# A change to a kernel

A Trainium2 kernel in Tile. Each change is traced through the code before it is run; then its result is given, and at the end why.

## The inputs

From the reference program:

~~~python
D_MODEL = 1024
BATCH = 1
SEQ = 1024
DEPTH = 2
MIX_WIDTH = D_MODEL
CONV_CH = MIX_WIDTH // 2
CONV_WIDTH = 31
SG_CH = MIX_WIDTH - CONV_CH
SG_HEADS = 4
SG_HEAD_DIM = SG_CH // SG_HEADS
SG_CHUNK = 128
IN_AB = 2 * CONV_CH + 2 * SG_CH
DIFF_HEAD_DIM = 64
DIFF_HEADS = D_MODEL // (2 * DIFF_HEAD_DIM)
Q_BLOCK = 128
N_BUCKETS = 32
MAX_DISTANCE = 128
D_FF = 4 * D_MODEL
N_EVEN = (DEPTH + 1) // 2
N_ODD = DEPTH // 2
RMS_EPS = 1e-6
LN_EPS = 1e-5
SUBLN_EPS = 1e-5
kernel_name = "hybrid_conv_gmlp_diffattn_adaln_encoder"
_drawn_inputs = setup_inputs
def setup_inputs(seed: int = 0) -> dict:
    key = jax.random.key(seed)
    ks = iter(jax.random.split(key, 40))
    nrm = lambda shape, s: jax.random.normal(next(ks), shape, jnp.float32) * s
    gain = lambda shape: 1.0 + nrm(shape, 0.02)
    D = D_MODEL
    return {
        "x": nrm((BATCH, SEQ, D), 1.0),
        "c": nrm((BATCH, D), 1.0),
        "mix_norm_g": gain((DEPTH, D)),
        "mix_mod_w": nrm((DEPTH, D, 3 * D), 0.5 * D ** -0.5),
        "mix_mod_b": nrm((DEPTH, 3 * D), 0.02),
        "ab_w_in": nrm((N_EVEN, D, IN_AB), D ** -0.5),
        "conv_w": nrm((N_EVEN, CONV_WIDTH, CONV_CH), CONV_WIDTH ** -0.5),
        "conv_b": nrm((N_EVEN, CONV_CH), 0.02),
        "conv_ln_g": gain((N_EVEN, CONV_CH)),
        "conv_ln_b": nrm((N_EVEN, CONV_CH), 0.02),
        "sg_ln_g": gain((N_EVEN, SG_CH)),
        "sg_ln_b": nrm((N_EVEN, SG_CH), 0.02),
        "sg_w": nrm((N_EVEN, SG_HEADS, SG_CHUNK, SG_CHUNK), SG_CHUNK ** -0.5),
        "sg_b": nrm((N_EVEN, SG_HEADS, SG_CHUNK), 0.02),
        "ab_w_out": nrm((N_EVEN, MIX_WIDTH, D), MIX_WIDTH ** -0.5),
        "attn_w_qkv": nrm((N_ODD, D, 3 * D), D ** -0.5),
        "lam_q1": nrm((N_ODD, DIFF_HEAD_DIM), 0.1),
        "lam_k1": nrm((N_ODD, DIFF_HEAD_DIM), 0.1),
        "lam_q2": nrm((N_ODD, DIFF_HEAD_DIM), 0.1),
        "lam_k2": nrm((N_ODD, DIFF_HEAD_DIM), 0.1),
        "subln_g": gain((N_ODD, 2 * DIFF_HEAD_DIM)),
        "attn_w_out": nrm((N_ODD, D, D), D ** -0.5),
        "rel_bias_table": nrm((N_BUCKETS, DIFF_HEADS), 0.2),
        "mlp_norm_g": gain((DEPTH, D)),
        "mlp_mod_w": nrm((DEPTH, D, 3 * D), 0.5 * D ** -0.5),
        "mlp_mod_b": nrm((DEPTH, 3 * D), 0.02),
        "mlp_w1": nrm((DEPTH, D, D_FF), D ** -0.5),
        "mlp_w2": nrm((DEPTH, D_FF, D), D_FF ** -0.5),
        "final_norm_g": gain((D,)),
    }
def setup_inputs(seed=0):
    import zlib
    import numpy as np
    out = dict(_drawn_inputs(seed))
    spreads = {}
    factors = {'mix_norm_g': 8.0,
     'conv_b': 64.0,
     'conv_ln_g': 64.0,
     'conv_ln_b': 64.0,
     'sg_ln_g': 8.0,
     'sg_ln_b': 8.0,
     'sg_b': 8.0,
     'lam_q1': 3.654,
     'lam_q2': 5.672,
     'lam_k2': 4.53,
     'subln_g': 64.0,
     'rel_bias_table': 28.517,
     'mlp_norm_g': 4.735,
     'final_norm_g': 7.55}
    for name, (base, spread) in spreads.items():
        noise = np.random.default_rng([zlib.crc32(name.encode()), seed]).standard_normal(out[name].shape)
        drawn = base * np.exp(spread * noise) if base else spread * noise
        out[name] = __import__('jax').numpy.asarray(drawn.astype(out[name].dtype))
    for name, factor in factors.items():
        out[name] = (out[name] * factor).astype(out[name].dtype)
    return out
~~~

## The kernel

This version passes the check below. Parts that the changes do not touch are left out, as marked.

~~~python
import math
from contextlib import ExitStack
import numpy as np
import concourse.bass as bass
import concourse.tile as tile
from concourse import mybir
from concourse._compat import with_exitstack
F32 = mybir.dt.float32
F32R = mybir.dt.float32r
AF = mybir.ActivationFunctionType
ALU = mybir.AluOpType
SB = bass.MemoryType.SB
PSUM = bass.MemoryType.PSUM
DRAM = bass.MemoryType.DRAM
P = 128
D = 1024
T = 1024
KT = D // P
C = 512
NC = T // C
H = 8
FF = 4096
NPH = 4
LAM_INIT = 0.8 - 0.6 * math.exp(-0.3)
RMS_EPS = 1e-6
LN_EPS = 1e-5
SUB_EPS = 1e-5
TAPS = 31
PAD = TAPS // 2
DVE_TAPS = 21
V_MIXG, V_MLPG, V_FING = 0, 16, 32
V_MODB = 40
V_CW = V_MODB + 96
V_CB = V_CW + 124
V_CLG, V_CLB = V_CB + 4, V_CB + 8
V_SLG, V_SLB = V_CB + 12, V_CB + 16
V_SUB = V_CB + 20
NV = V_SUB + 1
@with_exitstack
def trunk(ctx: ExitStack, tc: tile.TileContext, t_in, out):
    nc = tc.nc
    dve, act, pool, pe, sp = nc.vector, nc.scalar, nc.gpsimd, nc.tensor, nc.sync
    def f32(ap):
        return ap.bitcast(F32)
    def opened(**kw):
        return tc.tile_pool(reuse_waits="tile", **kw)
    const = ctx.enter_context(tc.tile_pool(name="const", bufs=1))
    dram = ctx.enter_context(tc.tile_pool(name="dram", bufs=1, space=DRAM))
    wp = ctx.enter_context(tc.tile_pool(name="wp", bufs=3))
    hp = ctx.enter_context(tc.tile_pool(name="hp", bufs=1))
    tmp = ctx.enter_context(tc.tile_pool(name="tmp", bufs=1))
    small = ctx.enter_context(tc.tile_pool(name="small", bufs=6))
    NOSYNC = mybir.DependencyInfo(mybir.DependencyClass.NoSync, mybir.DependencyReason.DATA)
    vec = const.tile([P, NV], F32, name="vec")
    mod = const.tile([P, 96], F32, name="mod")
    gA = const.tile([P, 32], F32, name="gA")
    ident = const.tile([P, P], F32, name="ident")
    ones_r = const.tile([P, P], F32R, name="ones_r")
    one = tmp.tile([P, P], F32, name="one", tag="sq", bufs=2)
# ... lines 60 to 62 left out
    eps_r = const.tile([P, 1], F32, name="eps_r")
    eps_l = const.tile([P, 1], F32, name="eps_l")
    pool.memset(eps_r, RMS_EPS)
    pool.memset(eps_l, LN_EPS)
    def load(dst, src):
        sp.dma_start(out=dst, in_=src)
    psb = []
    def bank():
        return psb[-1].tile([P, C], F32, name="ps", tag="mm")
    later = []
    def soon(fn, tiles=2):
        later.append([tiles, fn])
    def tick(n=1):
        for e in later:
            e[0] -= n
        while later and later[0][0] < 0:
            later.pop(0)[1]()
    def prep(src, own=None):
        raw = wp.tile([P, D], F32, name="raw", tag="raw", bufs=3)
        load(raw, src)
        hi = (own or wp).tile([P, D], F32R, name="whi", tag="whi", bufs=1 if own else 3)
        lo = (own or wp).tile([P, D], F32R, name="wlo", tag="wlo", bufs=1 if own else 3)
        act.copy(out=hi, in_=raw)
        pool.tensor_tensor(out=lo, in0=raw, in1=f32(hi), op=ALU.subtract)
        return hi, lo
    class Stream:
        def __init__(self, srcs, ahead=2):
            self.srcs, self.ahead, self.got, self.n = srcs, ahead, {}, 0
        def get(self, i):
            while self.n < min(len(self.srcs), i + 1 + self.ahead):
                self.got[self.n] = prep(self.srcs[self.n])
                self.n += 1
            return self.got[i]
    newest = [None]
    def mm3(ps, wh, wl, ah, al, first, last, resumed=False):
        pe.matmul(ps, wh, ah, start=first, stop=False, skip_group_check=resumed)
        pe.matmul(ps, wh, al, start=False, stop=False, skip_group_check=resumed)
        newest[0] = pe.matmul(ps, wl, ah, start=False, stop=last, skip_group_check=resumed)
    def kcol(k):
        return slice(k * P, (k + 1) * P)
    condp = ExitStack()
    cond = condp.enter_context(tc.tile_pool(name="cond", bufs=1, side="right"))
    cact = cond.tile([P, D], F32, name="cact")
    load(cact, bass.AP(t_in["c"].tensor, t_in["c"].offset, [[0, P], [1, D]]))
    csig = wp.tile([P, D], F32, name="raw", tag="raw", bufs=3)
    act.activation(out=csig, in_=cact, func=AF.Sigmoid)
    dve.tensor_tensor(out=cact, in0=cact, in1=csig, op=ALU.mult)
    def mod_unit(d, n, on_dve, after=None):
        raw = cond.tile([P, D], F32, name="mraw", tag="mraw", bufs=2)
        load(raw, t_in["modw"][d, n])
        acc = mod[:, d * 24 + n:d * 24 + n + 1]
        if on_dve:
            i = dve.tensor_tensor_reduce(out=raw, in0=raw, in1=cact, op0=ALU.mult, op1=ALU.add,
                                         scale=1.0, scalar=0.0, accum_out=acc)
        else:
            i = pool.tensor_tensor(out=raw, in0=raw, in1=cact, op=ALU.mult)
            act.activation(out=raw, in_=raw, func=AF.Copy, accum_out=acc)
        if after is not None:
            tc.add_manual_dep(i.ins, after.ins.name, NOSYNC, reason="in the background")
    G_COL = [V_MIXG, V_MLPG, V_MIXG + 8, V_MLPG + 8]
    def mod_fin(d, n0, n1):
        cols = slice(d * 24 + n0, d * 24 + n1)
        vb = slice(V_MODB + d * 24 + n0, V_MODB + d * 24 + n1)
        dve.tensor_tensor(out=mod[:, cols], in0=mod[:, cols], in1=vec[:, vb], op=ALU.add)
        if 8 <= n0 < 16:
            a, b = n0 - 8, n1 - 8
            dve.scalar_tensor_tensor(out=gA[:, d * 8 + a:d * 8 + b], in0=mod[:, cols], scalar=1.0,
                                     in1=vec[:, G_COL[d] + a:G_COL[d] + b], op0=ALU.add, op1=ALU.mult)
    def shift(d, m):
        return mod[:, d * 24 + m:d * 24 + m + 1]
    def gate(d, m):
        return mod[:, d * 24 + 16 + m:d * 24 + 17 + m]
    def gcol(d, m):
        return gA[:, d * 8 + m:d * 8 + m + 1]
    def vcol(v):
        return vec[:, v:v + 1]
    background = []
    def bg(n=1):
        for _ in range(n):
            if background:
                background.pop(0)()
    def queue_mod(d, groups, after=None):
        for n0 in groups:
            for n in range(n0, n0 + 8):
                on_dve = d != 1 or n % 2 == 0
                background.append(lambda d=d, n=n, on_dve=on_dve: mod_unit(d, n, on_dve, after or newest[0]))
            background.append(lambda d=d, n0=n0: mod_fin(d, n0, n0 + 8))
    def pin(after):
        t = act.preload_act_table_set("natural_log_exp_and_others")
        tc.add_manual_dep(t.ins, after.ins.name, NOSYNC, reason="table load")
        return t
    def rstd_of(ps, n, eps_t, width=C, after=None):
        v = tmp.tile([P, C], F32, name="v", tag="ht", bufs=3)[:, :width]
        dve.tensor_scalar(out=v, in0=ps, scalar1=1.0 / n, scalar2=eps_t, op0=ALU.mult, op1=ALU.add)
        return newton(v, ps, 1.0 / n, eps_t, width, after)
    def newton(v, src, scale, bias, width=C, after=None):
        ln = tmp.tile([P, C], F32, name="ln", tag="ln")[:, :width]
# ... lines 160 to 163 left out
        r = tmp.tile([P, C], F32, name="r", tag="r", bufs=2)[:, :width]
# ... lines 165 to 170 left out
    class Norm:
        def __init__(self, on_pe=False):
            self.on_pe = on_pe
            self.s, self.n, self.rstd, self.last = {}, {}, {}, {}
        def add(self, c, xt, width=C):
            n = self.n[c] = self.n.get(c, 0) + 1
            sq = tmp.tile([P, C], F32, name="sq", tag="sq", bufs=2)[:, :width]
# ... lines 178 to 184 left out
            elif n == 2:
                ss = tmp.tile([P, C], F32, name="ss", tag="ss", bufs=2)[:, :width]
# ... lines 187 to 190 left out
        def fin(self, c, width=C, pinned=False):
            if not self.on_pe:
                ps = bank()[:, :width]
                self.last[c] = pe.matmul(ps, ones, self.s[c], start=True, stop=True)
                self.s[c] = ps
            self.rstd[c] = rstd_of(self.s[c], D, eps_r, width, self.last[c] if pinned else None)
        def h(self, c, m, xt, d):
            t = tmp.tile([P, C], F32, name="ht", tag="ht", bufs=3)
            dve.scalar_tensor_tensor(out=t, in0=xt, scalar=gcol(d, m), in1=self.rstd[c], op0=ALU.mult, op1=ALU.mult)
            if d % 2:
                hf = hp.tile([P, C], F32, name="hf", tag="h", bufs=32)
                act.activation(out=hf, in_=t, func=AF.Identity, bias=shift(d, m))
                return hf
            hh = hp.tile([P, C], F32R, name="hh", tag="h", bufs=32)
            hl = hp.tile([P, C], F32R, name="hl", tag="h", bufs=32)
            if m % 2 and d > 1:
                act.activation(out=t, in_=t, func=AF.Identity, bias=shift(d, m))
                act.copy(out=hh, in_=t)
# ... lines 209 to 213 left out
    def split(out_h, out_l, src, lo_eng=None):
        act.copy(out=out_h, in_=src)
        (lo_eng or dve).tensor_tensor(out=out_l, in0=src, in1=f32(out_h), op=ALU.subtract)
    def open_x():
        st = ExitStack()
        xp = st.enter_context(opened(name="xp", bufs=1, side="right"))
        return st, [[xp.tile([P, C], F32, name=f"x{m}_{c}") for c in range(NC)] for m in range(KT)]
# ... lines 221 to 225 left out
    def upd(ps, d, m, c, xin=None):
        xo = x[m][c]
        dve.scalar_tensor_tensor(out=xo, in0=ps, scalar=gate(d, m), in1=xo if xin is None else xin,
                                 op0=ALU.mult, op1=ALU.add)
    def gemm(ps, w, acts, ks, c, first=True, last=True):
        wh, wl = w
        for k in ks:
            mm3(ps, wh[:, kcol(k)], wl[:, kcol(k)], acts[k][c][0], acts[k][c][1],
                first and k == ks[0], last and k == ks[-1])
    ks8 = list(range(KT))
    def project(get_w, acts, order, d, dn, pinned=False, part=None):
# ... lines 237 to 259 left out
        for g in groups:
            w = [get_w(m) for m in g]
            for c in range(NC):
                if g[0] == 5 and c == 1:
                    for m in range(5):
                        nrm.add(1, x[m][1])
                for m, wm in zip(g, w):
                    tick()
                    ps = bank()
                    gemm(ps, wm, acts, order, c)
# ... lines 270 to 272 left out
                if g[0] == 5:
                    def ready(c=c):
                        nrm.fin(c, pinned=pinned and c == 0)
                        for m in range(KT):
                            hn[m][c] = nrm.h(c, m, x[m][c], dn)
                    soon(ready)
        return hn
    with opened(name="mix", bufs=1) as mp, opened(name="mixps", bufs=8, space=PSUM) as psum:
# ... lines 281 to 287 left out
        def stripes(name):
            return Stream([t_in[name][i] for i in range(4)], ahead=1)
# ... lines 290 to 303 left out
            def part(m, c, kk):
                ws = slice((kk % 2) * C + m * P, (kk % 2) * C + (m + 1) * P)
                mm3(gps[m][c], wh[:, ws], wl[:, ws], h[kk][c][0], h[kk][c][1], kk == 0, kk == KT - 1)
# ... lines 307 to 317 left out
        sgw = mp.tile([P, 512], F32, name="sgw")
        sgb = mp.tile([P, 4, P], F32, name="sgb")
# ... lines 320 to 323 left out
        tb = small.tile([32, H], F32, name="tb", tag="tb", bufs=1)
        load(tb, t_in["tbl"])
        oh = [mp.tile([32, T], F32, name="oh", tag="pr", bufs=2) for _ in range(2)]
# ... lines 327 to 329 left out
        def glu(i, c, pg, pv):
            if c == 0:
                a = mp.tile([P, T + 2 * PAD], F32, name="ap", tag="ap", bufs=4)
                pool.memset(a[:, 0:PAD], 0.0)
                pool.memset(a[:, PAD + T:], 0.0)
                padded.append(a)
            sg = tmp.tile([P, C], F32, name="sg", tag="ht", bufs=3)
            act.activation(out=sg, in_=pg, func=AF.Sigmoid)
            dve.tensor_tensor(out=padded[i][:, PAD + c * C:PAD + (c + 1) * C], in0=pv, in1=sg, op=ALU.mult)
# ... lines 339 to 341 left out
        tsp = dram.tile([H, 2048], F32, name="tsp")
        tsr = [dram.tile([P, 2048], F32, name=f"tsr{j}") for j in range(2)]
        for j in range(4):
# ... lines 345 to 347 left out
            trow = tmp.tile([H, C], F32, name="trow", tag="sq", bufs=2)
            act.activation(out=trow, in_=ps[0:H, :], func=AF.Copy, scale=-1.0)
            load(tsp[:, js], trow)
        lv = tmp.tile([P, 4, 64], F32, name="lv", tag="ss", bufs=2)
        load(lv.rearrange("p a b -> p (a b)"), bass.AP(t_in["lam"].tensor, t_in["lam"].offset, [[0, P], [1, 256]]))
        ls = small.tile([P, 2], F32, name="ls", tag="ls", bufs=1)
        nlam = const.tile([P, 1], F32, name="nlam")
# ... lines 355 to 359 left out
        subg = const.tile([P, 1], F32, name="subg")
# ... lines 361 to 382 left out
        mv = small.tile([P, 8, 2], F32, name="mv", tag="mv", bufs=1)
        vr = small.tile([P, 8], F32, name="vr", tag="vr", bufs=1)
        for t in range(8):
            g = mrp.tile([P, C], F32, name="vg", tag="vg", bufs=8)
            act.activation(out=g, in_=vps[t], func=AF.Gelu)
            st6 = small.tile([P, 6], F32, name="st6", tag="st6", bufs=2)
# ... lines 389 to 393 left out
        vv = small.tile([P, 8], F32, name="vv", tag="vv", bufs=1)
        vt = small.tile([P, 8], F32, name="vt", tag="vt", bufs=1)
# ... lines 396 to 409 left out
        def gating(g):
            for c in range(NC):
                pm = bank()
                for n in range(4):
                    pe.matmul(pm[:, n * P:(n + 1) * P], vg[c * 4 + n][:, g * P:(g + 1) * P],
                              sgw[:, g * P:(g + 1) * P], start=n == 0, stop=n == 3)
                tt = tmp.tile([P, C], F32, name="tt", tag="ht", bufs=3)
                dve.scalar_tensor_tensor(
                    out=tt.rearrange("p (n q) -> p n q", q=P), in0=pm.rearrange("p (n q) -> p n q", q=P),
                    scalar=vcol(V_SLG + g), in1=sgb[:, g:g + 1, :].broadcast_to([P, 4, P]),
                    op0=ALU.mult, op1=ALU.add)
                dve.tensor_tensor(out=zs[g][c], in0=zs[g][c], in1=tt, op=ALU.mult)
        for g in range(4):
            w = wu.get(g)
            us = []
            for c in range(NC):
                pu = bank()
                gemm(pu, w, h, ks8, c)
                u = mrp.tile([P, C], F32, name="u", tag="u", bufs=8)
# ... lines 429 to 436 left out
        def htile():
            return (hp.tile([P, C], F32R, name="zh", tag="h", bufs=32),
                    hp.tile([P, C], F32R, name="zl", tag="h", bufs=32))
# ... lines 440 to 449 left out
        def project_half(half, c, i):
            w = wu.get(4 + 4 * (1 - half) + i)
            for m in (2 * (i % 4), 2 * (i % 4) + 1):
                tick()
                ps = bank()
                for k in range(4):
                    ws = kcol((m % 2) * 4 + k)
                    mm3(ps, w[0][:, ws], w[1][:, ws], *z[4 * half + k][c], k == 0, k == 3)
                upd(ps, 0, m, c)
                if half == 0:
                    nrm.add(c, x[m][c])
# ... lines 461 to 463 left out
        for i in range(4):
            a = padded[i]
            a0 = mp.tile([P, T], F32, name="a0", tag="cv", bufs=6)
            a1 = mp.tile([P, T], F32, name="a1", tag="cv", bufs=6)
            def cw(w):
                return vcol(V_CW + w * 4 + i)
            act.activation(out=a1, in_=a[:, DVE_TAPS:DVE_TAPS + T], func=AF.Copy, scale=cw(DVE_TAPS))
            for w in range(DVE_TAPS + 1, TAPS):
                pr = mp.tile([P, T], F32, name="pr", tag="pr", bufs=2)
                act.activation(out=pr, in_=a[:, w:w + T], func=AF.Copy, scale=cw(w))
                conv_end = pool.tensor_tensor(out=a1, in0=a1, in1=pr, op=ALU.add)
            dve.tensor_scalar(out=a0, in0=a[:, 0:T], scalar1=cw(0), scalar2=vcol(V_CB + i), op0=ALU.mult, op1=ALU.add)
            for w in range(1, DVE_TAPS):
                dve.scalar_tensor_tensor(out=a0, in0=a[:, w:w + T], scalar=cw(w), in1=a0, op0=ALU.mult, op1=ALU.add)
            dve.tensor_tensor(out=a0, in0=a0, in1=a1, op=ALU.add)
            acc.append(a0)
        queue_mod(1, [8, 0], conv_end)
        queue_mod(1, [16])
        bg(18)
        rs = []
        for c in range(NC):
            cs = slice(c * C, (c + 1) * C)
            pmean = bank()
            for i in range(4):
                pe.matmul(pmean, ones, acc[i][:, cs], start=i == 0, stop=i == 3)
            pvar = bank()
            for i in range(4):
                y = acc[i][:, cs]
                dve.scalar_tensor_tensor(out=y, in0=pmean, scalar=-1.0 / 512, in1=y, op0=ALU.mult, op1=ALU.add)
                sq = tmp.tile([P, C], F32, name="sq", tag="sq", bufs=2)
                act.activation(out=sq, in_=y, func=AF.Square)
                last = pe.matmul(pvar, ones, sq, start=i == 0, stop=i == 3)
            rs.append(rstd_of(pvar, 512, eps_l, after=last if c == 0 else None))
        for c in range(NC):
            cs = slice(c * C, (c + 1) * C)
            for i in range(4):
                y = acc[i][:, cs]
                dve.tensor_tensor(out=y, in0=y, in1=rs[c], op=ALU.mult)
                sg = tmp.tile([P, C], F32, name="sg", tag="ht", bufs=3)
                act.activation(out=sg, in_=y, func=AF.Sigmoid, scale=vcol(V_CLG + i), bias=vcol(V_CLB + i))
                dve.tensor_scalar(out=y, in0=y, scalar1=vcol(V_CLG + i), scalar2=vcol(V_CLB + i),
                                  op0=ALU.mult, op1=ALU.add)
                dve.tensor_tensor(out=y, in0=y, in1=sg, op=ALU.mult)
                z[i][c] = htile()
                split(*z[i][c], y)
        for i in range(4):
            for c in range(NC):
                project_half(1, c, i)
        h = [[None] * NC for _ in range(KT)]
        for c, seq in ((0, (0, 1, 2, 3)), (1, (3, 2, 1, 4))):
            for i in seq:
                project_half(0, c, i)
            def ready(c=c):
                nrm.fin(c, pinned=c == 0)
                for m in range(KT):
                    h[m][c] = nrm.h(c, m, x[m][c], 1)
            soon(ready)
    UP = ("X1", "Z", "Y1", "X2", "Y2", "X3", "X4")
    DOWN = ("X1", "Y1", "X2", "Y2", "X3", "Z", "X4")
    LAST_USE = {"Y2": 0, "X3": 2, "X4": 3}
    def mlp(l, d, nxt):
        with opened(name="mlp", bufs=1) as mp, opened(name="mlpps", bufs=4, space=PSUM) as psum:
            psb.append(psum)
            nrm = Norm()
            f = [[hp.tile([P, C], F32, name="f", tag="h", bufs=32) for c in range(NC)] for m in range(KT)]
            tt = [mp.tile([P, C], F32, name=f"t{k}") for k in range(4)]
            raw = {}
            def fetch(g, q):
                if g == 2 * NPH:
                    return
                for u in range(2):
                    if q == 0 or (q, u) == (1, 0):
                        t = wp.tile([P, D], F32, name="raw", tag="raw", bufs=3)
                    else:
                        t = mp.tile([P, D], F32, name="raw", tag=f"raw{q}{u}")
                    load(t, t_in["wm"][l, g, q, u])
                    raw[g, q, u] = t
            def left(g, p, u):
                a11, a12, a21, a22 = (raw[g, q, u] for q in range(4))
                src = {"X1": a11, "Z": a12, "Y1": a21, "X2": a21, "Y2": a11, "X3": a21, "X4": a22}[p]
                eng = pool if g == 0 else dve
                if p == "Y1":
                    eng.tensor_tensor(out=a21, in0=a21, in1=a22, op=ALU.add)
                elif p == "X2":
                    eng.tensor_tensor(out=a21, in0=a21, in1=a11, op=ALU.subtract)
                elif p == "Y2":
                    eng.tensor_tensor(out=a11, in0=a12, in1=a21, op=ALU.subtract)
                elif p == "X3":
                    eng.tensor_tensor(out=a21, in0=a22, in1=a21, op=ALU.subtract)
                hi = wp.tile([P, D], F32R, name="whi", tag="whi", bufs=3)
                lo = wp.tile([P, D], F32R, name="wlo", tag="wlo", bufs=3)
                split(hi, lo, src, pool)
                return hi, lo
            def right(g, p, k, c1):
                b = h if g % 2 == 0 else f
                b11, b12, b21, b22 = b[k][c1], b[k][1 - c1], b[4 + k][c1], b[4 + k][1 - c1]
                t = tt[k] if g % 2 == 0 else b12
                hi = mp.tile([P, C], F32R, name="bhi", tag="b", bufs=12)
                lo = mp.tile([P, C], F32R, name="blo", tag="b", bufs=12)
                src = {"X1": b11, "Z": b21, "Y1": t, "X2": t, "Y2": b22, "X4": t}.get(p)
                if p == "Y1":
                    dve.tensor_tensor(out=t, in0=b12, in1=b11, op=ALU.subtract)
                elif p == "X2":
                    dve.tensor_tensor(out=t, in0=b22, in1=t, op=ALU.subtract)
                elif p == "X3":
                    src = tmp.tile([P, C], F32, name="t3", tag="ht", bufs=3)
                    dve.tensor_tensor(out=src, in0=t, in1=b11, op=ALU.subtract)
                elif p == "X4":
                    dve.tensor_tensor(out=t, in0=b21, in1=t, op=ALU.subtract)
                split(hi, lo, src)
                return hi, lo
            def relu2(t, src):
                dve.scalar_tensor_tensor(out=t, in0=src, scalar=0.0, in1=src, op0=ALU.max, op1=ALU.mult)
            def up_done(p, i, ps):
                (c11, c12), (c21, c22) = f[i], f[4 + i]
                if p in ("X1", "Y1", "X2"):
                    act.copy(out={"X1": c11, "Y1": c22, "X2": c12}[p], in_=ps)
                elif p == "X4":
                    act.activation(out=c21, in_=ps, func=AF.Relu)
                    act.activation(out=c21, in_=c21, func=AF.Square)
                else:
                    t = {"Z": c11, "Y2": c12, "X3": c22}[p]
                    dve.tensor_tensor(out=t, in0=ps, in1=t, op=ALU.add)
                    relu2(t, t)
            def down_done(p, i, ps, c1):
                m = i if p in ("X1", "Z", "X2", "Y2") else 4 + i
                c = c1 if p in ("X1", "Z", "X4") else 1 - c1
                dve.scalar_tensor_tensor(out=x[m][c], in0=ps, scalar=gate(d, m), in1=x[m][c],
                                         op0=ALU.mult, op1=ALU.add)
            steps = [(g, p) for g in range(2 * NPH) for p in (DOWN if g % 2 else UP)]
            def c1_of(g):
                return 1 if g == 2 * NPH - 1 else 0
            for q in range(4):
                fetch(0, q)
            lw = {(0, u): left(0, "X1", u) for u in range(2)}
            rw = {(0, k): right(0, "X1", k, 0) for k in range(4)}
            banks = {}
            for j, (g, p) in enumerate(steps):
                c1 = c1_of(g)
                if j == 1:
                    with tc.high_priority(offset=200):
                        tick(9)
                ahead = steps[j + 1] if j + 1 < len(steps) else None
                def prep_left(u):
                    if ahead:
                        lw[j + 1, u] = left(*ahead, u)
                        if u == 1:
                            gn, pn = ahead
                            if pn in LAST_USE:
                                fetch(gn + 1, LAST_USE[pn])
                            if pn == ("Z" if gn % 2 else "Y2"):
                                fetch(gn + 1, 1)
                def prep_right(k):
                    if ahead:
                        rw[j + 1, k] = right(*ahead, k, c1_of(ahead[0]))
                for u in range(2):
                    tick()
                    pair = (2 * u, 2 * u + 1)
                    if p in ("X1", "Y1", "Z"):
                        for i in pair:
                            banks[p[0], i] = psum.tile([P, C], F32, name="ps", tag="X" if p == "X1" else "mm")
                    for k in range(4):
                        for i in pair:
                            ws = slice((i % 2) * C + k * P, (i % 2) * C + (k + 1) * P)
                            wh, wl = lw[j, u]
                            mm3(banks[p[0], i], wh[:, ws], wl[:, ws], *rw[j, k],
                                k == 0 and p in ("X1", "Y1", "Z"), k == 3, p not in ("X1", "Y1", "Z"))
                        if k == 0:
                            prep_left(u)
                        elif k < 3:
                            prep_right(2 * u + k - 1)
                    for i in pair:
                        if g % 2 == 0:
                            up_done(p, i, banks[p[0], i])
                        else:
                            down_done(p, i, banks[p[0], i], c1)
                            if g == 2 * NPH - 1 and p in ("Y2", "X3", "Z", "X4"):
                                m = i if p in ("Y2", "Z") else 4 + i
                                c = 0 if p in ("Y2", "X3") else 1
                                nrm.add(c, x[m][c])
                if g == 2 * NPH - 1 and p in ("X3", "X4"):
                    soon(lambda c=0 if p == "X3" else 1: nxt(nrm, (c, None)))
                bg(2 if 1 < j < 7 else j > 6)
            if l == 1:
                tick(9)
    queue_mod(2, [8, 0, 16])
    queue_mod(3, [8, 0, 16])
    xsp = dram.tile([KT, NC, P, C], F32, name="xsp")
    def xs(m, sub):
        t = x[m][sub[0]]
        return t if sub[1] is None else t[:, sub[1] * 256:sub[1] * 256 + 256]
    def to_attn(nrm, sub):
        c = sub[0]
        nrm.fin(c)
        if c == 0:
            bg(100)
        for m in range(KT):
            h[m][c] = nrm.h(c, m, x[m][c], 2)
            load(xsp[m, c], x[m][c])
    to_attn.parts = ((0, None), (1, None))
    mlp(0, 1, to_attn)
    osp = dram.tile([H, 2, P, T], F32, name="osp")
    sed = dram.tile([H, NC, 4, P], F32, name="sed")
    ast = ctx.enter_context(ExitStack())
    ap = ast.enter_context(opened(name="at", bufs=1))
    atps = ctx.enter_context(ExitStack())
    psum = atps.enter_context(opened(name="atps", bufs=2, space=PSUM))
    psb.append(psum)
    if True:
        ws = Stream([t_in["wqkv"][m] for hd in range(H) for m in (8 + hd, hd, 16 + hd)], ahead=1)
        SC = -(64 ** -0.5)
        QUOTA = [(2, 5, 0, 0), (2, 5, 0, 0), (2, 3, 0, 0), (2, 4, 0, 0), (2, 3, 0, 0), (2, 4, 0, 0), (2, 3, 0, 0), (2, 4, 0, 0)]
        UNITS = (((0, 0), (1, 0), (2, 0), (0, 1), (1, 1), (2, 1)), ((0, 0), (0, 1), (1, 0), (2, 0), (1, 1), (2, 1)))
        def qkv(hd):
            K = [ap.tile([P, T], F32R, name=f"K{j}", tag="K", bufs=4) for j in range(2)]
            Vh = ap.tile([P, KT, P], F32R, name="Vh", tag="V", bufs=4)
            Vl = ap.tile([P, KT, P], F32R, name="Vl", tag="V", bufs=4)
            Q = [None] * NC
            res = (K, Q, Vh, Vl)
            yield res
            for which, c in UNITS[hd > 0]:
                cs = slice(c * C, (c + 1) * C)
                wh, wl = ws.get(3 * hd + which)
                tick()
                ps = bank()
                for k in range(KT):
                    mm3(ps, wh[:, kcol(k)], wl[:, kcol(k)], h[k][c][0], h[k][c][1], k == 0, k == KT - 1)
                    if k < KT - 1:
                        yield None
                with tc.high_priority(offset=300):
                    if which == 0:
                        act.copy(out=K[0][0:64, cs], in_=ps[0:64])
                        act.copy(out=K[1][64:128, cs], in_=ps[64:128])
                        dve.tensor_tensor(out=K[0][64:128, cs], in0=ps[0:64], in1=f32(K[0][0:64, cs]), op=ALU.subtract)
                        dve.tensor_tensor(out=K[1][0:64, cs], in0=ps[64:128], in1=f32(K[1][64:128, cs]), op=ALU.subtract)
                    elif which == 1:
                        qs = [ap.tile([P, C], F32R, name="Q", tag="Q", bufs=10) for _ in range(4)]
                        Q[c] = qs
                        act.activation(out=qs[0][0:64], in_=ps[0:64], func=AF.Copy, scale=SC)
                        act.activation(out=qs[2][64:128], in_=ps[64:128], func=AF.Copy, scale=SC)
                        dve.scalar_tensor_tensor(out=qs[1][0:64], in0=ps[0:64], scalar=SC, in1=f32(qs[0][0:64]),
                                                 op0=ALU.mult, op1=ALU.subtract)
                        dve.scalar_tensor_tensor(out=qs[3][64:128], in0=ps[64:128], scalar=SC, in1=f32(qs[2][64:128]),
                                                 op0=ALU.mult, op1=ALU.subtract)
                        for q in (0, 1):
                            load(f32(qs[q][64:128]), f32(qs[q][0:64]))
                            load(f32(qs[2 + q][0:64]), f32(qs[2 + q][64:128]))
                    else:
                        vT = tmp.tile([P, C], F32, name="vT", tag="ss", bufs=2)
                        act.copy(out=vT, in_=ps)
                        pt = bank()
                        for n in range(4):
                            pe.transpose(pt[:, n * P:(n + 1) * P], vT[:, n * P:(n + 1) * P], ident)
                        vs = slice(c * 4, c * 4 + 4)
                        split(Vh[:, vs, :].rearrange("p a b -> p (a b)"), Vl[:, vs, :].rearrange("p a b -> p (a b)"), pt)
                yield None
        class Head:
            def __init__(self, hd, K, Q, Vh, Vl):
                self.hd, self.K, self.Q, self.V = hd, K, Q, (Vh, Vl)
                self.B = apr.tile([P, 1920], F32, name="B", tag="B", bufs=2)
                src, rep = tsp[hd:hd + 1, :], tsr[hd % 2]
                load(rep, bass.AP(src.tensor, src.offset, [[0, P], [1, 2048]]))
                load(self.B, bass.AP(rep.tensor, rep.offset + 127, [[2047, P], [1, 1920]]))
            def softmax(self, qb, fill=None, between=0):
                c, qs = qb // 4, slice((qb % 4) * P, (qb % 4 + 1) * P)
                win = self.B[:, 896 - P * qb:896 - P * qb + T]
                E, s = [], small.tile([P, 2], F32, name="s", tag="s")
                for j in range(2):
                    if j and fill:
                        fill(between)
                    S = psum.tile([P, T], F32, name="S", tag="S", bufs=2)
                    for n in range(NC):
                        sl = slice(n * C, (n + 1) * C)
                        pe.matmul(S[:, sl], self.Q[c][2 * j][:, qs], self.K[j][:, sl], start=True, stop=False)
                        pe.matmul(S[:, sl], self.Q[c][2 * j + 1][:, qs], self.K[j][:, sl], start=False, stop=True)
                    L = apr.tile([P, T], F32, name="L", tag="E", bufs=4)
                    mn = small.tile([P, 1], F32, name="mn", tag="mn")
                    dve.tensor_tensor_reduce(out=L, in0=S, in1=win, op0=ALU.add, op1=ALU.min, scale=1.0,
                                             scalar=3e38, accum_out=mn)
                    act.activation(out=L, in_=L, func=AF.Exp, bias=mn, scale=-1.0, accum_out=s[:, j:j + 1])
                    E.append(L)
                if qb % 4 == 0:
                    self.se = small.tile([P, 4], F32, name="se", tag="se", bufs=3)
                r = small.tile([P, 1], F32, name="rs", tag="rs")
                dve.reciprocal(out=r, in_=s[:, 1:2])
                dve.scalar_tensor_tensor(out=r, in0=r, scalar=nlam, in1=s[:, 0:1], op0=ALU.mult, op1=ALU.mult)
                dve.scalar_tensor_tensor(out=E[0], in0=E[1], scalar=r, in1=E[0], op0=ALU.mult, op1=ALU.add)
                dve.scalar_tensor_tensor(out=self.se[:, qb % 4:qb % 4 + 1], in0=s[:, 0:1], scalar=SUB_EPS, in1=s[:, 0:1],
                                         op0=ALU.mult, op1=ALU.mult)
                if qb % 4 == 3:
                    load(sed[self.hd, c].rearrange("n p -> p n"), self.se)
                self.E = E[0]
            def turn(self, qb, E):
                if qb % 2 == 0:
                    self.A = [apr.tile([P, KT, 256], F32R, name="AT", tag=f"AT{i}", bufs=1) for i in range(2)]
                pt = psum.tile([P, KT, P], F32, name="pt", tag="T", bufs=1)
                for k in range(KT):
                    pe.transpose(pt[:, k, :], E[:, kcol(k)], ident)
                us = slice((qb % 2) * P, (qb % 2 + 1) * P)
                split(self.A[0][:, :, us], self.A[1][:, :, us], pt)
            def values(self, qb):
                c, pr = qb // 4, (qb % 4) // 2
                if pr == 0:
                    self.osb = tmp.tile([P, C], F32, name="osb", tag="ss", bufs=2)
                (Vh, Vl), (Ah, Al) = self.V, self.A
                po = bank()
                for k in range(KT):
                    pe.matmul(po[:, 0:256], Vh[:, k, :], Ah[:, k, :], start=k == 0, stop=False)
                    pe.matmul(po[:, 0:256], Vh[:, k, :], Al[:, k, :], start=False, stop=False)
                    pe.matmul(po[:, 0:256], Vl[:, k, :], Ah[:, k, :], start=False, stop=k == KT - 1)
                osb = self.osb
                act.copy(out=osb[:, pr * 256:(pr + 1) * 256], in_=po[:, 0:256])
                if pr == 1:
                    soon(lambda: self.norm(c, osb), 1)
            def norm(self, c, osb):
                hd = self.hd
                sq = tmp.tile([P, C], F32, name="sq", tag="sq", bufs=2)
                act.activation(out=sq, in_=osb, func=AF.Square)
                ps = bank()
                pe.matmul(ps, ones, sq, start=True, stop=True)
                w = tmp.tile([P, C], F32, name="w", tag="sq", bufs=2)
                load(w, bass.AP(sed.tensor, sed[hd, c].offset, [[0, P], [1, C]]))
                v = tmp.tile([P, C], F32, name="v", tag="ht", bufs=3)
                dve.scalar_tensor_tensor(out=v, in0=ps, scalar=1.0 / P, in1=w, op0=ALU.mult, op1=ALU.add)
                r = newton(v, v, 1.0, 0.0)
                dve.scalar_tensor_tensor(out=osb, in0=osb, scalar=subg, in1=r, op0=ALU.mult, op1=ALU.mult)
                if hd == H - 1:
                    o[hd][c] = (hp.tile([P, C], F32R, name="oh", tag="h", bufs=32),
                                hp.tile([P, C], F32R, name="ol", tag="h", bufs=32))
                    split(*o[hd][c], osb)
                else:
                    oh = tmp.tile([P, C], F32R, name="oh", tag="ht", bufs=3)
                    ol = tmp.tile([P, C], F32R, name="ol", tag="ht", bufs=3)
                    split(oh, ol, osb, pool)
                    load(osp[hd, 0][:, c * C:(c + 1) * C], f32(oh))
                    load(osp[hd, 1][:, c * C:(c + 1) * C], f32(ol))
        o = [[None] * NC for _ in range(H)]
        mid = []
        def early():
            yield None
            tick(9)
            for hd in range(H - 1):
                for c in range(NC):
                    th = hp.tile([P, C], F32R, name="th", tag="h", bufs=32)
                    tl = hp.tile([P, C], F32R, name="tl", tag="h", bufs=32)
                    load(f32(th), osp[hd, 0][:, c * C:(c + 1) * C])
                    load(f32(tl), osp[hd, 1][:, c * C:(c + 1) * C])
                    o[hd][c] = (th, tl)
            for m in range(4):
                t = ap.tile([P, T], F32, name="xm", tag="K" if m < 2 else "V", bufs=4)
                for c in range(NC):
                    load(t[:, c * C:(c + 1) * C], xsp[m, c])
                mid.append([t[:, 0:C], t[:, C:T]])
            for m in range(4):
                w = wo.get(m)
                for c in range(NC):
                    ps = bank()
                    for k in ks8[:-1]:
                        gemm(ps, w, o, [k], c, k == 0, k == KT - 2)
                        if k < KT - 2:
                            yield None
                    dve.scalar_tensor_tensor(out=mid[m][c], in0=ps, scalar=gate(2, m), in1=mid[m][c],
                                             op0=ALU.mult, op1=ALU.add)
                    yield None
        wo = Stream([t_in["wo1"][m] for m in range(KT)], ahead=0)
        gen = qkv(0)
        cur = next(gen)
        for _ in gen:
            pass
        tick(9)
        xst.close()
        condp.close()
        atr = ctx.enter_context(ExitStack())
        apr = atr.enter_context(opened(name="atr", bufs=1, side="right"))
        head = Head(0, *cur)
        head.softmax(0)
        for hd in range(H):
            last = hd + 1 == H
            gen = early() if last else qkv(hd + 1)
            nxt = next(gen)
            prev = None
            def fill(n):
                for _ in range(n):
                    next(gen, None)
            for qb in range(8):
                E = head.E
                n = QUOTA[qb]
                if qb < 7:
                    head.softmax(qb + 1, fill, n[0])
                elif not last:
                    new = Head(hd + 1, *nxt)
                    new.softmax(0, fill, n[0])
                fill(n[1])
                if prev is not None:
                    tick()
                    head.values(prev)
                    prev = None
                fill(n[2] + last)
                head.turn(qb, E)
                fill(n[3])
                if qb % 2:
                    prev = qb
            for _ in gen:
                pass
            tick()
            head.values(prev)
            head = new
        tick(9)
    atr.close()
    atps.close()
    xst, x = open_x()
    for c in range(NC):
        for m in range(4, KT):
            load(x[m][c], xsp[m, c])
    with opened(name="wops", bufs=8, space=PSUM) as psum:
        psb.append(psum)
        raw = wp.tile([P, 4, P], F32, name="raw", tag="raw", bufs=3)
        for m in range(4):
            load(raw[:, m, :], t_in["wo1"][m][:, kcol(KT - 1)])
        w7h = wp.tile([P, 4 * P], F32R, name="whi", tag="whi", bufs=3)
        w7l = wp.tile([P, 4 * P], F32R, name="wlo", tag="wlo", bufs=3)
        split(w7h, w7l, raw.rearrange("p a b -> p (a b)"), pool)
        h = project(wo.get, o, ks8, 2, 3, part=(mid, (w7h, w7l)))
    ast.close()
    def to_out(nrm, sub):
        c, half = sub
        key, w = (c, C) if half is None else (sub, 256)
        nrm.fin(key, w)
        t0 = c * C + (half or 0) * 256
        for m in range(KT):
            o = xs(m, sub)
            dve.scalar_tensor_tensor(out=o, in0=o, scalar=vcol(V_FING + m), in1=nrm.rstd[key],
                                     op0=ALU.mult, op1=ALU.mult)
            load(out[m][:, t0:t0 + w], o)
    to_out.parts = ((0, None), (1, 0), (1, 1))
    mlp(1, 3, to_out)
    xst.close()
def _units(w):
    k, m = w.shape
    return w.reshape(k // 1024, 8, P, m // P, P).transpose(3, 0, 2, 1, 4).reshape(m // P, k // 1024, P, 1024)
def _cols(v):
    return v.reshape(-1, P).T
def _stripes(w):
    return w.reshape(4, 2, P, 512).transpose(0, 2, 1, 3).reshape(4, P, 1024)
def _onehot():
    r = np.arange(-(T - 1), T)
    n = np.abs(r)
    big = 7 + sum((n >= t).astype(int) for t in (8, 12, 16, 23, 32, 46, 64, 91))
    b = np.where(r > 0, 16, 0) + np.where(n < 8, n, np.minimum(big, 15))
    o = np.zeros((32, 2048), np.float32)
    o[b, np.arange(2 * T - 1)] = 1.0
    return o
def _layout(i):
    a = {k: np.asarray(v) for k, v in i.items()}
    cw = a["conv_w"][0]
    vec = [_cols(a["mix_norm_g"]), _cols(a["mlp_norm_g"]), _cols(a["final_norm_g"])]
    for l in range(2):
        vec += [_cols(a["mix_mod_b"][l]), _cols(a["mlp_mod_b"][l])]
    vec += [_cols(cw.reshape(-1)), _cols(a["conv_b"][0]), _cols(a["conv_ln_g"][0]), _cols(a["conv_ln_b"][0]),
            _cols(a["sg_ln_g"][0]), _cols(a["sg_ln_b"][0]), _cols(a["subln_g"][0])]
    w_in = a["ab_w_in"][0]
    mods = [a["mix_mod_w"][0], a["mlp_mod_w"][0], a["mix_mod_w"][1], a["mlp_mod_w"][1]]
    w1 = a["mlp_w1"].reshape(2, 2, 4, P, NPH, 2, 2, 2, P)
    w2 = a["mlp_w2"].reshape(2, NPH, 2, 4, P, 2, 2, 2, P)
    wm = np.stack([w1.transpose(0, 4, 5, 1, 6, 3, 7, 2, 8), w2.transpose(0, 1, 5, 2, 6, 4, 7, 3, 8)], axis=2)
    wo0 = a["ab_w_out"][0].reshape(2, 4, P, 4, 2, P)
    return {
        "xT": a["x"][0].T.reshape(KT, P, T),
        "c": a["c"],
        "modw": np.stack([m.T.reshape(24, P, D) for m in mods]),
        "vec": np.concatenate(vec, axis=1),
        "wa": _units(w_in[:, :1536])[:, 0],
        "wg": _stripes(np.concatenate([w_in[:, 512:640], w_in[:, :128], w_in[:, 640:768], w_in[:, 128:256]], axis=1)),
        "wv": _stripes(w_in[:, 1536:]),
        "wo0": wo0.transpose(0, 3, 2, 4, 1, 5).reshape(8, P, 1024),
        "wqkv": _units(a["attn_w_qkv"][0])[:, 0],
        "wo1": _units(a["attn_w_out"][0])[:, 0],
        "wm": wm.reshape(2, 2 * NPH, 4, 2, P, 1024),
        "sgw": a["sg_w"][0].transpose(2, 0, 1).reshape(P, 512),
        "sgb": a["sg_b"][0].reshape(1, 512),
        "lam": np.concatenate([a["lam_q1"], a["lam_k1"], a["lam_q2"], a["lam_k2"]], axis=0).reshape(1, 256),
        "tbl": a["rel_bias_table"],
        "onehot": _onehot(),
        "ident": np.eye(P, dtype=np.float32),
    }
def kernel(**inputs):
    import concourse.bacc as _bacc
    from concourse.bass_utils import run_bass_kernel_spmd as _run
    nc = _bacc.Bacc("TRN2", target_bir_lowering=False, num_devices=1, dynamic_dma_scratch_size=1024)
    arrays, t_in = {}, {}
    for name, v in _layout(inputs).items():
        v = np.ascontiguousarray(v)
        arrays["in_" + name] = v
        t_in[name] = nc.dram_tensor("in_" + name, v.shape, mybir.dt.from_np(v.dtype), kind="ExternalInput").ap()
    out = nc.dram_tensor("out_T", (KT, P, T), F32, kind="ExternalOutput").ap()
    with tile.TileContext(nc, schedule_with_timeline_sim=True) as tc:
        trunk(tc, t_in, out)
    r = _run(nc, [arrays], core_ids=[0])
    got = r.results[0]["out_T"]
    return np.ascontiguousarray(got.reshape(D, T).T).reshape(1, T, D)
~~~

## The check

Each version is built for the chip and then run in the instruction-level simulator with its race detector on. The run must end, and the outputs must be finite and agree with the reference within bounds. A version can fail by a data race, a semaphore race, a deadlock, NaN or inf, wrong values, a read of memory that it has not written, or a refusal by the build. The simulator fills memory that was never written with NaN and refuses most reads of bytes that still belong to an earlier tile. Tile gives a tile its slot at its first write; tiles of one tag take their slots in the order in which the code first writes them, while other ready work may be reordered; a deadlock over slots is found when the kernel is built.

## Change 1, to the kernel above

~~~diff
--- before.py
+++ after.py
@@ -837,11 +837,11 @@
         apr = atr.enter_context(opened(name="atr", bufs=1, side="right"))
         head = Head(0, *cur)
         head.softmax(0)
+        prev = None
         for hd in range(H):
             last = hd + 1 == H
             gen = early() if last else qkv(hd + 1)
             nxt = next(gen)
-            prev = None
             def fill(n):
                 for _ in range(n):
                     next(gen, None)
@@ -856,18 +856,18 @@
                 fill(n[1])
                 if prev is not None:
                     tick()
-                    head.values(prev)
+                    prev[0].values(prev[1])
                     prev = None
                 fill(n[2] + last)
                 head.turn(qb, E)
                 fill(n[3])
                 if qb % 2:
-                    prev = qb
+                    prev = head, qb
             for _ in gen:
                 pass
-            tick()
-            head.values(prev)
             head = new
+        tick()
+        prev[0].values(prev[1])
         tick(9)
     atr.close()
     atps.close()
~~~

### Trace

1. The diff, hunk by hunk.
   - Hunk 1 moves `prev = None` out of the `hd` loop, so a pending pair survives from one head to the next.
   - Hunk 2a calls `prev[0].values(prev[1])`, which reads that Head's `A` (tags `AT0`, `AT1`, bufs=1) and `V` (bufs=4). It writes one `mm` bank (bufs=2) and `osb` (tag `ss`).
   - Hunk 2b stores `head, qb`.
   - Hunk 2c removes the per-head `tick()` and `values`, and places one pair after the loop.

2. Where does the pair for qb 6 and 7 go now? At qb=7 `prev = (head, 7)`. In the next `hd`, at qb=0, the emitted order is `softmax(1, fill, 2)`, `fill(5)`, `tick()`, `values(7)` of the old head, then `turn(0)`. With `QUOTA[0] = (2, 5, 0, 0)`, seven `next(gen)` calls precede the deferred values.

3. Does `turn(0)` of the new head take `AT0`/`AT1` before the old pair is read? It makes its tiles under `qb % 2 == 0`, but it is emitted after `values(7)`. The single slot is released by the old matmuls first, which closes this for all heads.

4. Do `qkv(hd+2)` writes take the old head's V slots first, for hd 0 to 5? `UNITS[1]` starts with (0,0), a K unit. Seven calls emit k=0..6, and the eighth emits k=7 and the K writes. V is first written in unit (2,0), the fourth, so its write follows the deferred read in code order. The line `head.softmax(qb + 1, fill, n[0])` with these counts closes it.

5. Is the delayed `norm` harmless for those heads? `soon(..., 1)` needs two ticks. Call 9 (unit (0,1)) brings the count to 0, and call 17 (unit (1,0), at qb=2) brings it to -1, so `norm` is emitted before `values(1)` makes a new `osb`. The two `ss` slots therefore have room, and `osp[hd]` is written during the next head. `sed[hd, 1]` was stored in that head's `softmax(7)`. Heads 0 to 5 hold.

6. What does hd=7 do, where `gen = early()`? The initial `next(gen)` stops at the first `yield None`. The first `fill` call, inside `softmax(1)`, runs `tick(9)` and then `load(f32(th), osp[hd, 0][:, c * C:(c + 1) * C])` for hd 0..6 and c 0..1. Who has written `osp[6, :][:, 512:1024]` by then? Only head 6's `norm(1, osb)` writes it, through `load(osp[hd, 0]...)` and `load(osp[hd, 1]...)`.

7. In the kernel before the change, `values(7)` of head 6 ran at the end of hd=6. It queued that norm, and the `tick(9)` in `early` flushed it just before the loads. Now `tick(9)` finds no such entry: head 6's `values(7)` comes after seven fills, and its `norm` later still. So the loads for `o[6][1]`, high and low, precede in code the only store of those bytes. Tile derives dependencies from accesses in traced order, so the store becomes a write after that read and no wait is made for the data.

8. The c=0 half of `osp[6]` has its norm queued by `values(3)` during head 6, so it is present. The first seven calls run unit m=0, c=0 over k=0..6 and use only c=0 data. The eighth and later use `o[6][1]`, whose bytes came from DRAM that nothing had written: NaN fill. They enter `mid[m][1]`, then x, and nothing reloads them.

9. Could the build stop first over slots? `xm` for m=2,3 has tag `V` and takes head 6's slots (heads alternate pairs), while head 6's `values(7)` is now emitted later. Those loads wait for that read to release the slots. The read itself needs `A`, `V` and a second `mm` bank; unit (0,0) needs `xm` 0 from the `K` slots, whose readers were all emitted earlier. Nothing printed makes `values(7)` depend on `xm` 2 or 3, so other ready work can go ahead of the waiting loads. An in-order treatment of the SP loads could make a cycle with the following `wo.get(0)` load, so a smaller chance of deadlock stays.

10. The tail after the loop: `prev` is (head 7, 7), and `tick(9)` flushes its norm, so `o[7][1]` is filled before `project`. That is sound.

11. Weighing: the read of `osp[6]`, columns 512 to 1023, before any write is certain on every schedule. NaN downstream is its consequence, and the slot cycle is only possible. The forecast is a read of unwritten DRAM in `early`.

Verdict before the run: it reads memory that it has not written, or goes out of bounds (chance of passing: 3 in 100).

### Result

The version produced NaN or inf.

~~~text
NonfiniteError: osp_7732 has 65536 nan elements, 100%
~~~

## Trying a fix

Steps 6 to 8 found this fault. The 65536 NaN elements of `osp_7732` equal 128 × 512, one c=1 load in `early`. Head 6 must queue its last norm before `early` runs `tick(9)`; its `values(7)` therefore has to be emitted at the end of its own iteration.

~~~diff
--- before.py
+++ after.py
@@ -866,4 +866,8 @@
             for _ in gen:
                 pass
+            if hd == H - 2:
+                tick()
+                prev[0].values(prev[1])
+                prev = None
             head = new
         tick()
~~~

Head 6 now emits `tick()` and `values(7)` after its generator ends, so `tick(9)` in `early` emits the missing stores before the loads, as before the change. This also frees its V slots before `xm` takes them. Heads 0 to 5 stay deferred: their V, `AT` and `osb` readers precede the next writers in code. Head 7 flushes after the loop. The small remaining risk is a hidden slot or bank deadlock in the deferred heads. Chance of passing: 90 in 100.

The patched version passed the check.

The pass confirms that head 6's norm now reaches `osp` before `early` loads it, and that the deferral at the other six head boundaries builds and runs; the patched version was not run on a chip. It cures the fault and gives up the change at one boundary, from head 6 to head 7. "has to be emitted at the end of its own iteration" is too strong: holding back only head 6's c=1 loads until its norm is emitted would also serve.

## Why change 1 failed

The deciding rule is that a dependency follows the order in which accesses are traced, and it comes from Tile's access tracking: a load traced before the only store of its bytes gets no wait for them, and the store is ordered behind the load instead. Before the change, `head.values(prev)` closed each head's iteration, so the norm it queued was already pending when `early` resumed. A chip would be harmed: it would load whatever the DRAM held (not run).

The trace in hindsight. The forecast named the right cause; its verdict was a read of unwritten memory, which the run reports as NaN. Steps 6 and 7 decided it.

Step 8 is false in "The eighth and later use `o[6][1]`": a unit of `early` takes seven calls, so the eighth uses `o[0][1]`, and `o[6][1]` is first used in the fourteenth, at k=6. Its route "then x, and nothing reloads them" rests on the left-out body of `project`; the message needs no such route, since it stops at `osp` itself.

Step 9's slot cycle is settled for the failing version, which was built and ran to the NaN. In the patched version head 6's `values(7)` is again emitted before the `xm` loads, so the question no longer arises there.

To carry over. When a change defers work, find where the code now emits the stores of that work, those that it only queues for later included, and check that every read of their bytes still follows them in traced order. Where a generator issues the reads, count its calls up to that point.
